# A change to a kernel

A Trainium2 kernel in Tile. Each change is traced through the code before it is run; then its result is given, and at the end why.

## The inputs

From the reference program:

~~~python
D_MODEL = 1024
BATCH = 1
SEQ = 256
DEPTH = 2
CTX_LEN = 256
GRID_W = 64
HEAD_DIM = 64
N_HEADS = 8
N_KV_HEADS = 2
GQA = N_HEADS // N_KV_HEADS
ATTN_WIDTH = N_HEADS * HEAD_DIM
KV_WIDTH = N_KV_HEADS * HEAD_DIM
WINDOW = 128
ATTN_BLOCK = 128
ATTN_SCALE = HEAD_DIM ** -0.5
ROPE_BASE = 10000.0
CONV_WIDTH = D_MODEL // 4
GM_WIDTH = D_MODEL // 4
GM_GROUPS = 4
GM_HEAD = GM_WIDTH // GM_GROUPS
CHUNK = 128
MIX_WIDTH = ATTN_WIDTH + CONV_WIDTH + GM_WIDTH
IN_WIDTH = ATTN_WIDTH + 2 * KV_WIDTH + 3 * CONV_WIDTH + 2 * GM_WIDTH
SPLIT_POINTS = (ATTN_WIDTH,
                ATTN_WIDTH + KV_WIDTH,
                ATTN_WIDTH + 2 * KV_WIDTH,
                ATTN_WIDTH + 2 * KV_WIDTH + CONV_WIDTH,
                ATTN_WIDTH + 2 * KV_WIDTH + 2 * CONV_WIDTH,
                ATTN_WIDTH + 2 * KV_WIDTH + 3 * CONV_WIDTH,
                ATTN_WIDTH + 2 * KV_WIDTH + 3 * CONV_WIDTH + GM_WIDTH)
N_GROUPS = 4
EXP_PER_GROUP = 8
TOP_K = 2
MOE_BLOCK = 128
def setup_inputs(seed=0):
    out = dict(first_inputs(seed))
    for name, value in second_inputs(seed + 1).items():
        if name != "x":
            out[name + "_2"] = value
    return out
def setup_inputs(seed=0):
    import zlib
    import numpy as np
    out = dict(_drawn_inputs(seed))
    spreads = {}
    factors = {'attn_sink': 8.0,
     'gm_bs': 5.396,
     'b_rg': 6.98,
     'b_re': 3.906,
     'swa_sinks_2': 8.0,
     'ssm_norm_w_2': 3.565,
     'norm_xq_w_2': 8.0,
     'norm_mem_w_2': 8.0}
    for name, (base, spread) in spreads.items():
        noise = np.random.default_rng([zlib.crc32(name.encode()), seed]).standard_normal(out[name].shape)
        drawn = base * np.exp(spread * noise) if base else spread * noise
        out[name] = __import__('jax').numpy.asarray(drawn.astype(out[name].dtype))
    for name, factor in factors.items():
        out[name] = (out[name] * factor).astype(out[name].dtype)
    return out
~~~

## The kernel

This version passes the check below. Parts that the changes do not touch are left out, as marked.

~~~python
import math
from collections import deque
from contextlib import ExitStack
import numpy as np
import concourse.bass as bass
import concourse.tile as tile
from concourse import mybir
from concourse.bass import ds
import concourse._compat as _compat
def _warn_once_fixed(msg, *args, **kwargs):
    pass
_compat.warn_once_per_call_stack = _warn_once_fixed
# ... lines 13 to 15 left out
BF = mybir.dt.bfloat16
I32 = mybir.dt.int32
AF = mybir.ActivationFunctionType
OP = mybir.AluOpType
AX = mybir.AxisListType
PSUM = bass.MemoryType.PSUM
DRAM = bass.MemoryType.DRAM
P = 128
D = 1024
KD = 8
S = 256
NEG = -1e30
ALPHA = 4.0 ** 0.25
# ... lines 29 to 39 stand in the diff
    while p < len(caps):
        c = caps[p]
        if c >= P:
            lists["b"] += [(P, [p], b) for b in range(0, c, P)]
            p += 1
        else:
            n = P // c
            assert caps[p:p + n] == [c] * n
            lists["m" if c == 64 else "s"].append((c, list(range(p, p + n)), 0))
            p += n
    groups, blocks, stages = [], [], []
    for i, pat in enumerate(order):
# ... lines 52 to 63 stand in the diff
    i = np.arange(P)
    out = {}
    ident = np.eye(P, dtype=f)
    tri = np.concatenate([(i[:, None] <= i[None, :]).astype(f), np.ones((P, 384), f)], 1)
    mA = np.where(i[None, :] > i[:, None], f(NEG), f(0))
    mB = np.where(i[None, :] < i[:, None], f(NEG), f(0))
    mC = np.where(i[None, :] <= i[:, None], f(NEG), f(0))
    sel2 = np.zeros((P, 2), f)
    for j in range(4):
        sel2[32 * j, 0] = 1
        sel2[32 * j + 1, 1] = 1
    iota = np.tile(np.arange(256, dtype=f), (P, 1))
# ... lines 76 to 82 stand in the diff
    out["cst_m"] = np.concatenate([mA, mB, mC, tri], 1)
    def rot(half):
        r = np.zeros((P, P), f)
        for k in range(P):
            if k % (2 * half) < half:
                r[k, k + half] = -1
            else:
                r[k, k - half] = 1
        return r.T.copy()
    dup = [np.zeros((P, P), f) for _ in range(2)]
# ... lines 93 to 95 left out
    freqs = (np.float32(10000.0) ** (-np.arange(16, dtype=f) / f(16))).astype(f)
    t = np.arange(S)
    row, colp = (t // 64).astype(f), (t % 64).astype(f)
    ang = np.zeros((P, S), f)
# ... lines 100 to 102 left out
    out["cst_1"] = np.concatenate([rot(16), dup[0], dup[1], np.cos(ang), np.sin(ang)], 1)
    inv = (f(1.0) / (f(10000.0) ** (np.arange(0, 64, 2, dtype=f) / f(64)))).astype(f)
    ang2 = np.zeros((P, S), f)
    for d in range(P):
        ang2[d] = t.astype(f) * inv[d % 32]
    out["cst_2"] = np.concatenate([rot(32), dup[0], dup[1], np.cos(ang2), np.sin(ang2)], 1)
# ... lines 109 to 111 left out
class Stream:
# ... lines 113 to 115 left out
        self.free = {}
        self.q, self.ready, self.n = deque(), deque(), 0
    def add(self, level, pool, slots):
        self.free[level] = deque((pool, f"ws{level}_{i}", level) for i in range(slots))
# ... lines 120 to 137 left out
    def get(self):
        assert self.ready, "stream empty"
        return self.ready.popleft()
    def done(self, units):
        for _, slot in units:
            self.free[slot[2]].append(slot)
        self.pump()
    def push_kn(self, src, ks, n, level=0):
# ... lines 146 to 160 left out
    def get_kn(self, ks, n):
        per = self.UNIT // n
        units, views = [], []
# ... lines 164 to 171 left out
        self.hi, self.lo = hi, lo
    def __getitem__(self, ix):
        return Pair(self.hi[ix], self.lo[ix])
class Kern:
# ... lines 176 to 180 left out
        self.modT, self.bada, self.plans = {}, {}, {}
    def rpool(self, name):
        return self.tc.tile_pool(name=name, bufs=1, side="right")
    def nm(self, s):
        self.uid += 1
        return f"{s}_{self.uid}"
    def ev(self, out, in_, scale=None, bias=None, eng=None):
        nc = self.nc
        n = in_.free_size()
        if eng is None:
            eng = "act" if self.ld["act"] <= self.ld["dve"] else "dve"
        self.ld[eng] += n + 150
        if eng == "act":
            if scale is None and bias is None:
                nc.scalar.copy(out, in_)
            else:
                nc.scalar.activation(out, in_, AF.Identity, scale=1.0 if scale is None else scale,
                                     bias=0.0 if bias is None else bias)
        else:
            if scale is None and bias is None:
                nc.vector.tensor_copy(out, in_)
            elif bias is None:
                nc.vector.tensor_scalar(out, in_, scale, None, op0=OP.mult)
            else:
                nc.vector.tensor_scalar(out, in_, scale, bias, op0=OP.mult, op1=OP.add)
    def pt(self, tag="mm", shape=None, dt=F32):
        return self.ps.tile(shape or [P, 512], dt, name=self.nm("ps" + tag), tag=tag,
                            bufs={"mm": 4, "t": 2, "s": 2}[tag])
    def mm(self, out, lhsT, rhs, start, stop):
        self.nc.tensor.matmul(out, lhsT, rhs, start=start, stop=stop)
# ... lines 211 to 214 left out
    def pair(self, pool, shape, name, bufs=1):
        return Pair(*(pool.tile(shape, F32R, name=self.nm(name + z), tag=name + z, bufs=bufs) for z in "hl"))
    def split(self, out, src, eng="dve", hi_eng="act"):
# ... lines 218 to 222 left out
        e.tensor_tensor(out.lo, src, out.hi.bitcast(F32), op=OP.subtract)
# ... lines 224 to 226 left out
    def get_split(self, n=256):
        ws = self.ws
# ... lines 229 to 233 left out
    def tr(self, out, in_):
        n = in_.shape[0]
        self.nc.tensor.transpose(out, in_, self.ident[0:n, 0:n])
    def setup(self, es):
        nc, tc = self.nc, self.tc
        a = self.a
        cp = es.enter_context(tc.tile_pool(name="const", bufs=1))
# ... lines 241 to 252 left out
        self.ident = take(128)
        self.sel2 = take(2)
        self.iota = take(256)
        self.rcol = take(4)
        self.w4 = take(4)
        self.w8 = take(8)
        self.col = take(2)
# ... lines 260 to 265 left out
        self.tri = cp.tile([P, 512], BF, name="trib")
# ... lines 267 to 275 left out
    def rows_to_cols(self, pool, src, n, name, queue=None):
# ... lines 277 to 279 left out
        ps = self.pt("s")
# ... lines 281 to 292 left out
    def ln_norm(self, pool, mv):
# ... lines 294 to 298 left out
        nb = pool.tile([P, 1], F32, name=self.nm("nb"), tag="nb", bufs=4)
# ... lines 300 to 306 left out
        ps = self.pt("s")
# ... lines 308 to 313 left out
    def push_ada(self, l, n0, n1, level=0):
        for n in range(n0, n1):
            self.ws.push_kn(self.a["w_ada"][l][:, n * 512:(n + 1) * 512], KD, 512, level)
# ... lines 317 to 323 left out
    def ada_chunk(self, l, n, pool):
        nc = self.nc
        ps = self.pt("mm")
        w, units = self.ws.get_kn(KD, 512)
        for k in range(KD):
            j = 32 * (k % 4)
            self.mm(ps[j:j + 32, :], self.cT[:, k, :], w[k], k < 4, k >= 4)
        self.ws.done(units)
        part = pool.tile([P, 512], F32, name=self.nm("part"), tag="part", bufs=1)
        self.ev(part, ps)
        pT = self.pt("s")
        for j in range(4):
            self.mm(pT[:, 2 * j:2 * j + 2], part[:, j * P:(j + 1) * P], self.sel2, True, True)
        nc.vector.tensor_tensor(self.modT[l][:, n // 2, (n % 2) * 4:(n % 2) * 4 + 4, :],
                                pT[:, 0:8].rearrange("p (k c) -> p k c", c=2),
                                self.bada[l][:, 4 * n:4 * n + 4][:, :, None].to_broadcast([P, 4, 2]), op=OP.add)
# ... lines 340 to 342 left out
        ps = self.pt("s")
# ... lines 344 to 375 left out
        ps = self.pt("mm")
# ... lines 377 to 380 left out
        ps = self.pt("mm")
# ... lines 382 to 391 left out
        nc.gpsimd.tensor_tensor(t1, t, C, op=OP.mult)
# ... lines 393 to 402 left out
        nm = sm("nm")
# ... lines 404 to 422 left out
    def gqa_attention(self, pool, qT, kdup, v, q0, keys, masks, sinkB, scale, out, gate=None):
# ... lines 424 to 429 left out
        for kv in range(2):
            PT = pool.tile([P, nk, 2, 2, P], F32, name=self.nm("PT"), tag="PT", bufs=1)
            for cc in range(2):
# ... lines 433 to 446 left out
                for g0 in range(0, nk, 2):
                    g1 = min(nk, g0 + 2)
                    tp = self.pt("t")
# ... lines 450 to 466 left out
    def block1_layer(self, l, acc, hT, fill, after):
        nc, tc, a = self.nc, self.tc, self.a
        last = l == 1
        NT = 2 if last else 4
        N = NT * P
        es = ExitStack()
        e2 = ExitStack()
        mp = e2.enter_context(tc.tile_pool(name=f"mix{l}", bufs=1))
# ... lines 475 to 489 left out
        lp = es.enter_context(self.rpool(f"lp{l}"))
        logits = lp.tile([P, NT, 36], F32, name=f"logits{l}")
        tok = self.pair(es.enter_context(self.rpool(f"tokp{l}")), [P, NT, D], f"tok{l}")
        G2 = lp.tile([P, 1 if last else 2, D], F32, name=f"G2_{l}")
# ... lines 494 to 509 left out
    def dense_in(self, l, last, NT, hT, fill, mixT):
        nc, tc, a = self.nc, self.tc, self.a
        N = NT * P
        pq = nc.scalar if last else nc.sync
        with ExitStack() as es:
# ... lines 515 to 518 left out
            C, Sn = c1[:, 384:640], c1[:, 640:896]
# ... lines 520 to 528 left out
            with self.rpool(f"att{l}") as ap_:
# ... lines 530 to 555 left out
                def ada():
                    for ll, n in todo.pop(0):
                        self.ada_chunk(ll, n, dp)
# ... lines 559 to 608 left out
                for c in range(2):
                    nc.scalar.activation(mixT[:, 6 + c, :], self.fm(w, c, hT, 0, N), AF.Gelu_apprx_tanh)
                ada()
# ... lines 612 to 615 left out
                for t in range(NT):
                    bs = dp.tile([P, 6], F32, name=self.nm("gbs"), tag="gbs", bufs=2)
                    nc.vector.bn_stats(bs, gv[:, t, :])
                    mv = dp.tile([P, 2], F32, name=self.nm("gmv"), tag="gmv", bufs=2)
                    nc.vector.bn_aggr(mv, bs)
# ... lines 621 to 623 left out
                    nc.vector.reciprocal(rs, sd)
                    nc.vector.tensor_scalar(gv[:, t, :], gv[:, t, :], mv[:, 0:1], rs, op0=OP.subtract, op1=OP.mult)
                for c in range(2):
                    ps = self.pt("mm")
                    for t in range(NT):
                        for h in range(2):
                            g = 2 * c + h
                            o = ps[64 * h:64 * h + 64, t * P:(t + 1) * P]
                            self.mm(o, gv[:, t, g * 64:(g + 1) * 64], gmT[:, g, :], True, False)
                            self.mm(o, self.ones[0:1, 0:64], gmb[0:1, g * P:(g + 1) * P], False, True)
                    nc.vector.tensor_tensor(mixT[:, 6 + c, :], mixT[:, 6 + c, :], ps[:, :N], op=OP.mult)
# ... lines 635 to 643 stand in the diff
        for i, chunks in enumerate(self.ADA[l]):
            if i == 0:
                self.push_cols(w, 0, 768, level)
            elif i >= n:
                self.push_cols(w, 768 + (i - n) * 256, 1024 + (i - n) * 256, level)
            for ll, m in chunks:
                self.push_ada(ll, m, m + 1, level)
        self.ws.push_kn(self.a["w_out"][l][:, 0:512], KD, 512, level)
    def dense_out(self, l, last, NT, acc, mixT, wr, br, lgc, lbc, logits, tok, G2):
        nc, tc, a = self.nc, self.tc, self.a
        who = (0, 0, 1, 1)[:NT]
        nw = 1 if last else 2
        mod = self.modT[l]
        with tc.tile_pool(name=f"dout{l}", bufs=1) as dp:
            G1 = dp.tile([P, nw, D], F32, name=f"G1_{l}")
            A = dp.tile([P, nw, D], F32, name=f"A_{l}")
            B = dp.tile([P, nw, D], F32, name=f"B_{l}")
# ... lines 661 to 678 left out
            def router_rows():
# ... lines 680 to 683 left out
                dg = dp.tile([n, n, 36], F32, name=f"lindg{l}")
# ... lines 685 to 694 left out
            for h in range(2):
                wo, units = self.ws.get_kn(KD, 512)
                c = slice(h * 512, (h + 1) * 512)
                for t in range(NT):
# ... lines 699 to 706 left out
                    tp = self.pt("t")
# ... lines 708 to 711 left out
                    pl = self.pt("s")
# ... lines 713 to 732 left out
    def dense_out_tail(self, l, t, dp, acc, st, A, B, lin, lg, lb, pl, logits, tok):
# ... lines 734 to 737 left out
        rs, nb = self.ln_norm(dp, mv)
# ... lines 739 to 743 left out
        nc.scalar.activation(z, z, AF.Identity, scale=rs, bias=nb)
        hx = dp.tile([P, D], F32, name=self.nm("hx"), tag="hx", bufs=2)
        for h in range(2):
            c = slice(h * 512, (h + 1) * 512)
            e = nc.gpsimd if h else nc.vector
            e.tensor_tensor(hx[:, c], z[:, c], A[:, c], op=OP.mult)
            e.tensor_tensor(hx[:, c], hx[:, c], B[:, c], op=OP.add)
            self.split(tok[:, t, c], hx[:, c])
        nc.gpsimd.tensor_tensor(z, z, lg, op=OP.mult)
        nc.gpsimd.tensor_tensor(z, z, lb, op=OP.add)
    def route(self, pool, lg, NT, M, gate):
        nc = self.nc
        n = [0]
        def tl(*shape):
            n[0] += 1
            return pool.tile([P] + list(shape), F32, name=self.nm("rt"), tag=f"rt{n[0]}", bufs=1)
        def first_max(vals, wts, k):
            m = tl(NT)
            nc.vector.reduce_max(m, vals, axis=AX.X)
            d = tl(NT, k)
            nc.vector.tensor_tensor(d, vals, m[:, :, None].to_broadcast([P, NT, k]), op=OP.subtract)
            v = tl(NT, k)
            nc.vector.scalar_tensor_tensor(v, d, 0.0, wts[:, None, :].to_broadcast([P, NT, k]),
                                           op0=OP.is_ge, op1=OP.mult)
            mm_ = tl(NT)
            nc.vector.reduce_max(mm_, v, axis=AX.X)
            oh = tl(NT, k)
            nc.vector.tensor_tensor(oh, v, mm_[:, :, None].to_broadcast([P, NT, k]), op=OP.is_equal)
# ... lines 772 to 781 stand in the diff
        el = tl(NT, 8)
        nc.vector.reduce_sum(el, es.rearrange("p t g e -> p t e g"), axis=AX.X)
        m1, _, oh1 = first_max(el, self.w8, 8)
# ... lines 785 to 817 stand in the diff
            self.mm(pin[0:32, i * P:N], Mb[:, i, :], self.tri[:, 0:N - i * P], i == 0, i == NT - 1)
            self.mm(pmt[0:32, i * P:(i + 1) * P], Mb[:, i, :], self.identb, True, True)
        MT = tl([32, N], "MT")
        nc.scalar.copy(MT, pmt[0:32, :N])
        posT = tl([32, N], "posT")
        nc.vector.tensor_tensor(posT, pin[0:32, :N], MT, op=OP.mult)
        nc.vector.tensor_scalar(posT, posT, -1.0, None, op0=OP.add)
        cnt = tl([32, 1], "cnt")
        nc.vector.tensor_copy(cnt, pin[0:32, N - 1:N])
        key = tl([32, 1], "key")
        nc.vector.tensor_scalar(key, cnt, 32.0, self.col[0:32, 0:1], op0=OP.mult, op1=OP.add)
        dg = tl([32, 32], "dg")
        nc.vector.tensor_scalar(dg, self.ident[0:32, 0:32], key, None, op0=OP.mult)
        pk = self.pt("s")
        self.mm(pk[0:32, 0:32], self.ones[0:32, 0:32], dg, True, True)
        gt = tl([32, 32], "gt")
        rank = tl([32, 1], "rank")
        nc.vector.tensor_scalar(gt, pk[0:32, 0:32], key, 0.0, op0=OP.is_gt, op1=OP.add, accum_out=rank)
        perm = tl([32, 32], "perm")
        nc.vector.tensor_scalar(perm, self.iota[0:32, 0:32], rank, None, op0=OP.is_equal)
        pr = self.pt("s")
        self.mm(pr[0:1, 0:32], self.col[0:32, 1:2], perm, True, True)
        self.mm(pr[0:1, 32:64], cnt, perm, True, True)
        idx = pool.tile([1, 32], I32, name=self.nm("idx"))
        nc.vector.tensor_copy(idx, pr[0:1, 0:32])
        ov = tl([1, 32], "ov")
        nc.vector.tensor_tensor(ov, pr[0:1, 32:64], self.cap[NT][0:1, :], op=OP.is_gt)
        om = tl([1, 1], "om")
# ... lines 846 to 851 stand in the diff
        gT = tl([32, N], "gT")
        nc.scalar.copy(gT, pg[0:32, :N])
        psn = self.pt("s")
        for i in range(NT):
            self.mm(psn[:, i * 32:(i + 1) * 32], posT[:, i * P:(i + 1) * P], perm, True, True)
            self.mm(psn[:, 256 + i * 32:256 + (i + 1) * 32], gT[:, i * P:(i + 1) * P], perm, True, True)
        pos = pool.tile([P, NT, NE], F32, name=self.nm("pos"))
        gs = pool.tile([P, NT, NE], F32, name=self.nm("gs"))
# ... lines 860 to 862 left out
        self.mm(pst[0:32, :N], perm, posT, True, True)
        posS = pool.tile([32, N], F32R, name=self.nm("posS"))
        nc.vector.tensor_copy(posS, pst[0:32, :N])
        permT = pool.tile([32, 32], F32, name=self.nm("permT"))
        ppt = self.pt("s")
        self.tr(ppt[0:32, 0:32], perm)
        nc.vector.tensor_copy(permT, ppt[0:32, 0:32])
        return dict(idx=idx, flag=flag, pos=pos, gs=gs, posS=posS, permT=permT)
    def units(self, NT, stages, groups, reg):
        for l, _, z, g in stages:
            w, ps_, base = groups[g]
            if base:
                continue
            src, ks, n = {"A": ("w1", 8, 512), "B": ("w3", 8, 512), "C": ("w2", 4, 1024)}[z]
            per = Stream.UNIT // n
            for k0 in range(0, ks, per):
                for p in ps_:
                    self.ws.push_ex(self.a[src][l], reg(p), k0, per, n)
    def static_units(self, l, NT):
        for h in range(2):
            if h:
                self.ws.push_kn(self.a["w_out"][l][:, 512:D], KD, 512, 1)
# ... lines 885 to 915 stand in the diff
        def reg(p):
            def get():
                if p not in regs:
# ... lines 919 to 927 stand in the diff
        A, B = self.aff = [self.cp.tile([P, KD, 2], F32, name=f"aff_{z}") for z in "ab"]
        lg, lb = (self.rows_to_cols(tp, a[n][0].rearrange("(k p) -> k p", p=P), KD, n) for n in ("ln2_g", "ln2_b"))
        nc.vector.tensor_tensor(A, mod[:, 1], lg[:, :, None].to_broadcast([P, KD, 2]), op=OP.mult)
        nc.vector.tensor_tensor(B, mod[:, 1], lb[:, :, None].to_broadcast([P, KD, 2]), op=OP.mult)
        nc.vector.tensor_tensor(B, B, mod[:, 0], op=OP.add)
    def after_experts(self, l):
        if l == 0:
            self.push_ada(1, 6, 8, 1)
            self.push_dense(1, 1)
# ... lines 937 to 947 stand in the diff
                gb = [groups[g] for g in blocks[b]]
                n = len(gb) * P
                G = T([P, NT, 512], "G", 1, F32R)
                pgate = self.pt("s")
                for i, (w, ps_, base) in enumerate(gb):
                    nj, p0 = len(ps_), ps_[0]
                    nc.vector.tensor_tensor(
                        G[:, :, i * P:(i + 1) * P].rearrange("p t (j w) -> p t j w", j=nj),
                        self.iota[:, base:base + w][:, None, None, :].to_broadcast([P, NT, nj, w]),
                        pl["pos"][:, :, p0:p0 + nj][:, :, :, None].to_broadcast([P, NT, nj, w]),
                        op=OP.is_equal)
                Gf = G.bitcast(F32)
                xq = []
                def step(q):
                    xt = T([P, 2, 512], "xT", 4)
                    for kk in range(2):
                        k = 2 * q + kk
                        ps = self.pt("t")
                        for t in range(NT):
                            for z, src in enumerate((tok.hi, tok.lo)):
                                self.mm(ps[:, :n], src[:, t, k * P:(k + 1) * P], G[:, t, :n],
                                        t == 0 and z == 0, t == NT - 1 and z == 1)
                        self.ev(xt[:, kk, :n], ps[:, :n])
                    xq.append(xt)
                def gates():
                    for i, (w, ps_, base) in enumerate(gb):
                        for t in range(NT):
                            for j, p in enumerate(ps_):
                                self.mm(pgate[w * j:w * (j + 1), i:i + 1],
                                        Gf[:, t, i * P + w * j:i * P + w * (j + 1)], pl["gs"][:, t, p:p + 1],
                                        t == 0, t == NT - 1)
                    gcol = T([P, 4], "gcol", 2)
# ... lines 980 to 1008 stand in the diff
                w, ps_, base = groups[g]
                if not base:
                    W[z, ps_[0], kh] = [self.ws.get() for _ in ps_]
                return W[z, ps_[0], kh]
# ... lines 1013 to 1024 stand in the diff
                i = blocks[b].index(g)
                s0 = i * P
                if b != nb:
                    for q in range(len(nxt["xq"]), 4):
                        nxt["step"](q)
                    gcol = nxt["gates"]()
                    cur, nb = nxt, b
                if z in "AB":
                    ps = self.pt("mm")
                    for k in range(KD):
                        if k % 4 == 0:
                            u = get(z, g, k // 4)
                        for j in range(nj):
                            self.mm(ps[w * j:w * (j + 1), :], cur["xq"][k // 2][:, k % 2, s0 + w * j:s0 + w * (j + 1)],
                                    u[j][0][:, (k % 4) * 512:(k % 4 + 1) * 512], k == 0, k == KD - 1)
                        if k % 4 == 3:
                            release(z, g, k // 4)
                    if z == "A":
                        sil[g] = T([P, 512], "sil", 5)
                        nc.scalar.activation(sil[g], ps, AF.Silu)
# ... lines 1045 to 1052 stand in the diff
                        if self.small:
                            with tc.issue_after(self.ws.last):
                                for _ in range(min(4, len(self.small))):
                                    self.small.popleft()()
                            if not self.small:
                                self.block2_prepare()
                    continue
                h_ = sil.pop(g)
                tp = self.pt("t")
                for f in range(4):
                    self.tr(tp[:, f * P:(f + 1) * P], h_[:, f * P:(f + 1) * P])
                hT = T([P, 4, P], "hT", 2)
                self.ev(hT.rearrange("p f s -> p (f s)"), tp)
                if not any(zz == "B" and bb == b for bb, zz, _ in stages[si:]) and b + 1 < len(blocks):
                    if not any(zz == "C" and bb == b and not any(z3 == "B" and b3 == b for b3, z3, _ in stages[x:])
                               for x, (bb, zz, _) in enumerate(stages[:si])):
                        nxt = prep(b + 1)
                    if len(nxt["xq"]) < 4:
                        nxt["step"](len(nxt["xq"]))
                yps = [self.pt("mm"), self.pt("mm")]
                for k in range(4):
                    if k % 2 == 0:
                        u = get(z, g, k // 2)
                    for h in range(2):
                        for j in range(nj):
                            self.mm(yps[h][w * j:w * (j + 1), :], hT[:, k, w * j:w * (j + 1)],
                                    u[j][0][:, (k % 2) * 1024 + h * 512:(k % 2) * 1024 + (h + 1) * 512],
                                    k == 0, k == 3)
# ... lines 1081 to 1098 stand in the diff
        with tc.tile_pool(name=f"fb{l}", bufs=1) as fp:
            with tc.If(fv > 0):
                T = lambda shape, tag, bufs=1: fp.tile(shape, F32, name=self.nm("fb" + tag), tag=tag, bufs=bufs)
                ov = T([P, NT, NE], "ov")
                nc.vector.tensor_tensor(ov, pl["pos"], self.cap[NT][:, None, :].to_broadcast([P, NT, NE]), op=OP.is_ge)
                nc.vector.tensor_tensor(ov, ov, pl["gs"], op=OP.mult)
                ovT = T([32, NT * P], "ovT")
                ps = self.pt("mm")
                for t in range(NT):
                    self.tr(ps[0:32, t * P:(t + 1) * P], ov[:, t, :])
                nc.vector.tensor_copy(ovT, ps[0:32, :NT * P])
                ps = self.pt("s")
                for t in range(NT):
                    self.mm(ps[:, t * 32:(t + 1) * 32], ovT[:, t * P:(t + 1) * P], pl["permT"], True, True)
                ove = T([P, NT, NE], "ove")
                nc.vector.tensor_copy(ove.rearrange("p t e -> p (t e)"), ps[:, :NT * 32])
                cur = T([P, 1], "cur")
                nc.vector.memset(cur, 0.0)
                with tc.For_i(0, NE, 1) as e:
                    col = T([P, NE], "col")
                    nc.vector.tensor_scalar(col, self.iota[:, 0:NE], cur, None, op0=OP.is_equal)
                    oe = T([P, NT, NE], "oe")
                    nc.vector.tensor_tensor(oe, ove, col[:, None, :].to_broadcast([P, NT, NE]), op=OP.mult)
                    g = T([P, NT], "g")
                    nc.vector.reduce_sum(g, oe, axis=AX.X)
# ... lines 1124 to 1129 left out
                    for t in range(NT):
                        hx = T([P, D], "hx")
                        nc.vector.tensor_tensor(hx, tok.hi.bitcast(F32)[:, t, :], tok.lo.bitcast(F32)[:, t, :], op=OP.add)
                        xT = T([P, KD, P], "xT")
# ... lines 1134 to 1138 left out
                        hp = []
# ... lines 1140 to 1144 left out
                        h_ = T([P, 512], f"h{t}")
# ... lines 1146 to 1149 left out
                    for t in range(NT):
                        h_ = wt["h", t]
                        tp = self.pt("t")
# ... lines 1153 to 1165 left out
    def ln_z(self, pool, r):
        rs, nb = self.ln_stats(pool, r)
        self.nc.scalar.activation(r, r, AF.Identity, scale=rs, bias=nb)
    def ln2(self, l, acc):
        nc, tc, a = self.nc, self.tc, self.a
        with tc.tile_pool(name=f"ln2_{l}", bufs=1) as dp:
# ... lines 1172 to 1194 left out
    def norm_T(self, hT, xs, ssq, wcol):
        nc = self.nc
        with self.rpool(self.nm("ntmp")) as tp:
            dg = []
            for t in range(2):
                rs = self.rms_recip(tp, ssq[t])
                d = tp.tile([P, P], F32, name=self.nm("dg"))
# ... lines 1202 to 1256 left out
    def log1p_exp_neg_abs(self, pool, x, shape):
        nc = self.nc
        T = lambda n: pool.tile(shape, F32, name=self.nm(n), tag=n, bufs=1)
        e, w, ln, mk = T("lpe"), T("lpw"), T("lpl"), T("lpm")
        nc.vector.scalar_tensor_tensor(e, x, -1.0, x, op0=OP.mult, op1=OP.max)
        nc.scalar.activation(e, e, AF.Exp, scale=-1.0)
# ... lines 1263 to 1272 left out
    def params2_load(self, sp):
# ... lines 1274 to 1279 left out
        for l in range(2):
# ... lines 1281 to 1283 left out
            for k, n in (("wmix", "norm_mix_w_2"), ("wxq", "norm_xq_w_2"), ("wssm", "ssm_norm_w_2"),
                         ("nmw", "norm_mem_w_2"), ("cw", "conv_w_2"), ("cbias", "conv_b_2")):
                src = a[n][l].rearrange("t (c p) -> (t c) p" if k == "cw" else "(k p) -> k p", p=P)
# ... lines 1287 to 1301 left out
            for par in range(2):
                src = a["d_skip_2"][l]
# ... lines 1304 to 1337 left out
    def gates2(self, l, hT, dp):
        nc, r = self.nc, self.prm[l]
        fd = dp.tile([P, 2, 24], F32, name=f"fd{l}")
        ps = self.pt("s")
# ... lines 1342 to 1345 left out
        ps = self.pt("s")
# ... lines 1347 to 1349 left out
        lp = self.log1p_exp_neg_abs(dp, fd, [P, 2, 24])
# ... lines 1351 to 1362 left out
        ps = self.pt("s")
# ... lines 1364 to 1371 left out
        ps = self.pt("s")
# ... lines 1373 to 1389 left out
    def block2_layer(self, l, xs, ssq, start):
        nc, tc = self.nc, self.tc
        r = self.prm[l]
        with ExitStack() as es:
            ma = es.enter_context(self.rpool(f"b2m{l}"))
            mixA = self.pair(ma, [P, 8, S], f"mixA{l}")
            with ExitStack() as e2:
# ... lines 1397 to 1402 left out
                gates = self.gates2(l, hT, dp)
                fx = eh.enter_context(self.rpool(f"fox{l}"))
                with tc.tile_pool(name=f"swa{l}", bufs=1) as sp:
# ... lines 1406 to 1408 left out
                sp = e2.enter_context(tc.tile_pool(name=f"ssm{l}", bufs=1))
                self.fox_attention(l, fo, gates[3], fx, mixA)
                zg, xT = self.ssm_proj(l, hT, sp)
# ... lines 1412 to 1422 left out
    def swa_proj(self, l, hT, dp):
        nc, r = self.nc, self.prm[l]
        R, C, Sn = r["R"], r["C"], r["Sn"]
# ... lines 1426 to 1442 left out
        ps = self.pt("t")
# ... lines 1444 to 1477 left out
    def fox_attention(self, l, fo, c3, dp, mixT):
# ... lines 1479 to 1481 left out
        for qb in range(2):
# ... lines 1483 to 1485 left out
            for c in range(4):
# ... lines 1487 to 1497 left out
                tp = self.pt("t")
# ... lines 1499 to 1510 left out
    def ssm_proj(self, l, hT, dp):
# ... lines 1512 to 1518 left out
        xT = dp.tile([P, 12, S], F32, name=f"xT{l}")
# ... lines 1520 to 1534 left out
    def ssm(self, l, zg, xT, gates, es, xs, mixA):
# ... lines 1536 to 1550 left out
        ps = self.pt("t")
# ... lines 1552 to 1559 left out
        ps = self.pt("t")
# ... lines 1561 to 1571 left out
        for c in range(8):
# ... lines 1573 to 1579 left out
            M = dp.tile([P, 2, 2, P], F32, name=self.nm("dM"), tag="dM", bufs=2)
# ... lines 1581 to 1621 left out
        nc.scalar.activation(rb, rb, AF.Sqrt, scale=1.0 / 1024, bias=self.epsc)
        nc.vector.reciprocal(rb, rb)
        return rb
    def mem_attention(self, l, xs, ssq):
        nc = self.nc
        mkT, mv = self.kv[l]
        with ExitStack() as es:
            if l == 0:
                kp = es.enter_context(self.tc.tile_pool(name="mem1", bufs=1))
                m1 = self.pair(kp, [P, KD, S], "memT1")
                self.mem_T(1, m1)
                self.kv.append((self.kx_es.enter_context(self.rpool("kvx")).tile([P, KD, S], F32, name="mkT1"), None))
# ... lines 1634 to 1644 left out
            for h in range(4):
# ... lines 1646 to 1653 left out
                tp = self.pt("t")
# ... lines 1655 to 1707 left out
def body(tc, a, stop=None):
    nc = tc.nc
    k = Kern(tc, a)
    with ExitStack() as es:
        k.dr = es.enter_context(tc.tile_pool(name="dr", bufs=1, space=DRAM))
        k.ps = es.enter_context(tc.tile_pool(name="ps", bufs=1, space=PSUM))
        wp = es.enter_context(tc.tile_pool(name="wp", bufs=1))
        k.ws = Stream(nc)
# ... lines 1716 to 1720 left out
        xp = es.enter_context(tc.tile_pool(name="xp", bufs=1))
        acc = [xp.tile([P, D], F32, name=f"xs{t}") for t in range(2)]
        ec = ExitStack()
        cp = ec.enter_context(tc.tile_pool(name="xc", bufs=1))
# ... lines 1725 to 1742 left out
        def after0():
# ... lines 1744 to 1746 left out
            with tc.tile_pool(name="aff", bufs=1) as tp:
# ... lines 1748 to 1790 left out
~~~

## The check

Each version is built for the chip and then run in the instruction-level simulator with its race detector on. The run must end, and the outputs must be finite and agree with the reference within bounds. A version can fail by a data race, a semaphore race, a deadlock, NaN or inf, wrong values, a read of memory that it has not written, or a refusal by the build. The simulator fills memory that was never written with NaN and refuses most reads of bytes that still belong to an earlier tile. Tile gives a tile its slot at its first write; tiles of one tag take their slots in the order in which the code first writes them, while other ready work may be reordered; a deadlock over slots is found when the kernel is built.

## Change 1, to the kernel above

~~~diff
--- before.py
+++ after.py
@@ -29,11 +29,10 @@
 LN_EPS = 1e-6
 EPS = 1e-6
 NE = 32
-NSTATIC = 1
 CAPS = {4: [128] * 6 + [64] * 14 + [32] * 12,
         2: [128, 256] + [128] * 4 + [64] * 6 + [32] * 20}
-ORDER = {4: ("bs", "bmmb", "smbm", "mbsm", "bm"),
-         2: ("bs", "bbsm", "sbm", "sbm", "bsb")}
+ORDER = {4: ("b", "sbmm", "bmsb", "mbsm", "mbm"),
+         2: ("b", "bbsm", "sbsm", "bsm", "bsb")}
 def make_plan(caps, order):
     lists = {"b": [], "m": [], "s": []}
     p = 0
@@ -52,12 +51,8 @@
         ids = list(range(len(groups), len(groups) + len(pat)))
         groups += [lists[ch].pop(0) for ch in pat]
         blocks.append(ids)
-        seq = [(z, g) for z in "ABC" for g in ids]
-        if i == 0:
-            a, b = ids
-            seq = [("A", a), ("B", a), ("A", b), ("C", a), ("B", b), ("C", b)]
-        stages += [(i, z, g) for z, g in seq]
-    assert not any(lists.values())
+        stages += [(i, z, g) for z in "ABC" for g in ids]
+    assert not any(lists.values()) and groups[0] == (P, [0], 0) and blocks[0] == [0]
     return groups, blocks, stages
 def constants():
     f = np.float32
@@ -76,7 +71,7 @@
     rcol = np.stack([i, i % 64, i % 32, i + 128], 1).astype(f)
     w4 = np.tile(np.array([4, 3, 2, 1], f), (P, 1))
     w8 = np.tile(np.arange(8, 0, -1).astype(f), (P, 1))
-    col = np.stack([31 - i + np.where(i < NSTATIC, 1 << 20, 0), i], 1).astype(f)
+    col = np.stack([31 - i + np.where(i < 1, 1 << 20, 0), i], 1).astype(f)
     cap4 = np.tile(np.array(CAPS[4], f), (P, 1))
     cap2 = np.tile(np.array(CAPS[2], f), (P, 1))
     out["cst_a"] = np.concatenate([ident, sel2, iota, rcol, w4, w8, col, cap4, cap2], 1)
@@ -635,9 +630,8 @@
                 ada()
     ADA = {0: [[(0, 4), (0, 5)], [(0, 6)], [(0, 7)], [], [(0, 8)], [(0, 9)], [], [], [], []],
            1: [[(1, 4)], [(1, 5), (1, 8)], [(1, 9)], [], [], [], [], []]}
-    ADA_OUT = {0: [[(0, 10), (0, 11)], [(1, 3)], [], [], []],
+    ADA_OUT = {0: [[(0, 10), (0, 11)], [(1, 0), (1, 1)], [(1, 2)], [(1, 3)], []],
                1: [[(1, 10), (1, 11)], [], []]}
-    ADA_RT = {0: [[(1, 0)], [(1, 1)], [(1, 2)]], 1: [[], [], []]}
     def push_dense(self, l, level):
         w = self.a["w_in"][l]
         n = len(self.ADA[l]) - 5
@@ -772,10 +766,6 @@
             return m, d, oh
         g = lg[:, :, 0:4]
         _, dg, ohg = first_max(g, self.w4, 4)
-        nc.scalar.activation(dg, dg, AF.Exp)
-        pg = tl(NT)
-        nc.vector.reduce_sum(pg, dg, axis=AX.X)
-        nc.vector.reciprocal(pg, pg)
         es = tl(NT, 4, 8)
         nc.vector.tensor_tensor(es, lg[:, :, 4:36].rearrange("p t (g e) -> p t g e", g=4),
                                 ohg[:, :, :, None].to_broadcast([P, NT, 4, 8]), op=OP.mult)
@@ -785,33 +775,37 @@
         el2 = tl(NT, 8)
         nc.vector.scalar_tensor_tensor(el2, oh1, -1e30, el, op0=OP.mult, op1=OP.add)
         m2, _, oh2 = first_max(el2, self.w8, 8)
-        e2 = tl(NT)
-        nc.vector.tensor_tensor(e2, m2, m1, op=OP.subtract)
-        nc.scalar.activation(e2, e2, AF.Exp)
-        g1 = tl(NT)
-        nc.vector.tensor_scalar(g1, e2, 1.0, None, op0=OP.add)
-        nc.vector.reciprocal(g1, g1)
-        nc.vector.tensor_tensor(g1, g1, pg, op=OP.mult)
-        g2 = tl(NT)
-        nc.vector.tensor_tensor(g2, g1, e2, op=OP.mult)
         m8 = tl(NT, 8)
         nc.vector.tensor_tensor(m8, oh1, oh2, op=OP.add)
-        b8 = lambda x: x[:, :, None].to_broadcast([P, NT, 8])
-        nc.vector.tensor_tensor(oh1, oh1, b8(g1), op=OP.mult)
-        nc.vector.tensor_tensor(oh2, oh2, b8(g2), op=OP.mult)
-        nc.vector.tensor_tensor(oh1, oh1, oh2, op=OP.add)
         og = ohg[:, :, :, None].to_broadcast([P, NT, 4, 8])
         v4 = lambda x: x.rearrange("p t (g e) -> p t g e", g=4)
         nc.vector.tensor_tensor(v4(M), og, m8[:, :, None, :].to_broadcast([P, NT, 4, 8]), op=OP.mult)
-        nc.vector.tensor_tensor(v4(gate), og, oh1[:, :, None, :].to_broadcast([P, NT, 4, 8]), op=OP.mult)
-    def plan(self, pool, rp, NT, M, gate):
+        def gates():
+            nc.scalar.activation(dg, dg, AF.Exp)
+            pg = tl(NT)
+            nc.vector.reduce_sum(pg, dg, axis=AX.X)
+            nc.vector.reciprocal(pg, pg)
+            e2 = tl(NT)
+            nc.vector.tensor_tensor(e2, m2, m1, op=OP.subtract)
+            nc.scalar.activation(e2, e2, AF.Exp)
+            g1 = tl(NT)
+            nc.vector.tensor_scalar(g1, e2, 1.0, None, op0=OP.add)
+            nc.vector.reciprocal(g1, g1)
+            nc.vector.tensor_tensor(g1, g1, pg, op=OP.mult)
+            g2 = tl(NT)
+            nc.vector.tensor_tensor(g2, g1, e2, op=OP.mult)
+            b8 = lambda x: x[:, :, None].to_broadcast([P, NT, 8])
+            nc.vector.tensor_tensor(oh1, oh1, b8(g1), op=OP.mult)
+            nc.vector.tensor_tensor(oh2, oh2, b8(g2), op=OP.mult)
+            nc.vector.tensor_tensor(oh1, oh1, oh2, op=OP.add)
+            nc.vector.tensor_tensor(v4(gate), og, oh1[:, :, None, :].to_broadcast([P, NT, 4, 8]), op=OP.mult)
+        return gates
+    def plan(self, pool, rp, NT, Mb, gate, gates):
         nc = self.nc
         N = NT * P
         r = {}
         def tl(shape, name, dt=F32, p=rp):
             return p.tile(shape, dt, name=self.nm(name))
-        Mb = tl([P, NT, NE], "Mb", BF)
-        nc.vector.tensor_copy(Mb, M)
         pin = self.pt("mm")
         pmt = self.pt("mm")
         for i in range(NT):
@@ -846,6 +840,7 @@
         nc.vector.reduce_max(om, ov, axis=AX.X)
         flag = pool.tile([1, 1], I32, name=self.nm("flag"))
         nc.vector.tensor_copy(flag, om)
+        gates()
         pg = self.pt("mm")
         for i in range(NT):
             self.mm(pg[0:32, i * P:(i + 1) * P], gate[:, i, :], self.ident, True, True)
@@ -885,31 +880,20 @@
             for chunks in self.ADA_OUT[l][h:] if h else self.ADA_OUT[l][:1]:
                 for ll, n in chunks:
                     self.push_ada(ll, n, n + 1, 1)
-        for chunks in self.ADA_RT[l]:
-            for ll, n in chunks:
-                self.push_ada(ll, n, n + 1, 1)
         groups, blocks, stages = self.plans[NT] = make_plan(CAPS[NT], ORDER[NT])
-        n = 0
-        while all(p < NSTATIC for p in groups[stages[n][2]][1]):
-            n += 1
-        self.nstatic = n
-        self.units(NT, [(l, *x) for x in stages[:n]], groups, lambda p: lambda: p)
+        self.units(NT, [(l, *x) for x in stages[:3]], groups, lambda p: lambda: p)
     def moe(self, l, NT, lp, tok, logits, acc, G2):
         nc, tc, a = self.nc, self.tc, self.a
         groups, blocks, stages = self.plans[NT]
         with (self.rpool if NT == 2 else lambda n: tc.tile_pool(name=n, bufs=1))(f"rt{l}") as rp:
             M = rp.tile([P, NT, NE], F32, name=f"M{l}")
             gate = rp.tile([P, NT, NE], F32, name=f"gate{l}")
-            def ada(i):
-                for ll, n in self.ADA_RT[l][i]:
-                    self.ada_chunk(ll, n, rp)
-            ada(0)
-            self.route(rp, logits, NT, M, gate)
-            ada(1)
-            pl = self.plan(lp, rp, NT, M, gate)
-            ada(2)
-            if l == 0:
-                self.affine(rp)
+            gates = self.route(rp, logits, NT, M, gate)
+            Mb = rp.tile([P, NT, NE], BF, name=f"Mb{l}")
+            nc.vector.tensor_copy(Mb, M)
+            G, xT = self.gather0(rp, NT, M, Mb, tok)
+            pl = self.plan(lp, rp, NT, Mb, gate, gates)
+            self.expert0(rp, NT, pl, G, xT, gate, acc, G2)
         self.fallback(l, NT, pl, tok, acc, G2)
         idx = pl["idx"]
         regs = {}
@@ -919,9 +903,72 @@
                     regs[p] = nc.sync.value_load(idx[0:1, p:p + 1], min_val=0, max_val=NE - 1)
                 return regs[p]
             return get
-        self.units(NT, [(l, *x) for x in stages[self.nstatic:]], groups, reg)
+        self.units(NT, [(l, *x) for x in stages[3:]], groups, reg)
         self.after_experts(l)
         self.moe_main(l, NT, pl, tok, acc, G2)
+    def gather0(self, rp, NT, M, Mb, tok):
+        nc = self.nc
+        ps = self.pt("s")
+        for t in range(NT):
+            for i in range(t + 1):
+                self.mm(ps[:, t:t + 1], self.tri[:, 0:P] if i == t else self.tri[:, P:2 * P], Mb[:, i, 0:1],
+                        i == 0, i == t)
+        q = rp.tile([P, NT], F32, name=self.nm("pos0"))
+        nc.vector.tensor_tensor(q, ps[:, :NT], M[:, :, 0], op=OP.mult)
+        G = rp.tile([P, NT, P], F32R, name=self.nm("G0"))
+        nc.vector.tensor_tensor(G, self.iota[:, 1:P + 1][:, None, :].to_broadcast([P, NT, P]),
+                                q[:, :, None].to_broadcast([P, NT, P]), op=OP.is_equal)
+        xT = rp.tile([P, KD, P], F32, name=self.nm("xT0"))
+        for h in range(2):
+            c = slice(h * 512, (h + 1) * 512)
+            ps = self.pt("t")
+            for t in range(NT):
+                for z, src in enumerate((tok.hi, tok.lo)):
+                    self.mm(ps, G[:, t, :], src[:, t, c], t == 0 and z == 0, t == NT - 1 and z == 1)
+            x = rp.tile([P, 512], F32, name=self.nm("xg0"))
+            self.ev(x, ps)
+            ps = self.pt("t")
+            for k in range(4):
+                self.tr(ps[:, k * P:(k + 1) * P], x[:, k * P:(k + 1) * P])
+            self.ev(xT[:, 4 * h:4 * h + 4, :].rearrange("p k s -> p (k s)"), ps)
+        return G, xT
+    def expert0(self, rp, NT, pl, G, xT, gate, acc, G2):
+        nc = self.nc
+        T = lambda shape, tag, bufs, dt=F32: rp.tile(shape, dt, name=self.nm(tag), tag=tag, bufs=bufs)
+        hp = []
+        for z in "AB":
+            ps = self.pt("mm")
+            for k in range(KD):
+                if k % 4 == 0:
+                    u = self.ws.get()
+                self.mm(ps, xT[:, k, :], u[0][:, (k % 4) * 512:(k % 4 + 1) * 512], k == 0, k == KD - 1)
+                if k % 4 == 3:
+                    self.ws.done([u])
+            hp.append(ps)
+        h_ = rp.tile([P, 512], F32, name=self.nm("sil0"))
+        nc.scalar.activation(h_, hp[0], AF.Silu)
+        nc.vector.tensor_tensor(h_, h_, hp[1], op=OP.mult)
+        tp = self.pt("t")
+        for f in range(4):
+            self.tr(tp[:, f * P:(f + 1) * P], h_[:, f * P:(f + 1) * P])
+        hT = rp.tile([P, 4, P], F32, name=self.nm("hT0"))
+        self.ev(hT.rearrange("p f s -> p (f s)"), tp)
+        yps = [self.pt("mm"), self.pt("mm")]
+        for k in range(4):
+            if k % 2 == 0:
+                u = self.ws.get()
+            for h in range(2):
+                self.mm(yps[h], hT[:, k, :], u[0][:, (k % 2) * 1024 + h * 512:(k % 2) * 1024 + (h + 1) * 512],
+                        k == 0, k == 3)
+            if k % 2 == 1:
+                self.ws.done([u])
+        pg = self.pt("s")
+        Gf = G.bitcast(F32)
+        for t in range(NT):
+            self.mm(pg[:, 0:1], Gf[:, t, :], gate[:, t, 0:1], t == 0, t == NT - 1)
+        gcol = rp.tile([P, 1], F32, name=self.nm("gcol0"))
+        nc.vector.tensor_copy(gcol, pg[:, 0:1])
+        self.scatter(T, NT, pl, acc, G2, 0, *self.gated(T, yps, gcol))
     def affine(self, tp):
         nc, a = self.nc, self.a
         mod = self.modT[1]
@@ -937,11 +984,46 @@
         else:
             for i in range(2):
                 self.push_block2(i)
+    def gated(self, T, yps, gc):
+        nc = self.nc
+        yh, yl = [], []
+        for h in range(2):
+            a_ = T([P, 512], f"yh{h}", 1, F32R)
+            nc.scalar.activation(a_, yps[h], AF.Copy, scale=gc)
+            b_ = T([P, 512], f"yl{h}", 1, F32R)
+            nc.vector.scalar_tensor_tensor(b_, yps[h], gc, a_.bitcast(F32), op0=OP.mult, op1=OP.subtract)
+            yh.append(a_)
+            yl.append(b_)
+        return yh, yl
+    def scatter(self, T, NT, pl, acc, G2, g, yh, yl, end=None):
+        nc = self.nc
+        N = NT * P
+        w, ps_, base = self.plans[NT][0][g]
+        nj, p0 = len(ps_), ps_[0]
+        sel = T([32, nj, w], "sel", 2, F32R)
+        nc.gpsimd.tensor_copy(sel, self.ident[0:32, p0:p0 + nj][:, :, None].to_broadcast([32, nj, w]))
+        pp = self.pt("s")
+        self.mm(pp[:, :N], sel.rearrange("p j w -> p (j w)"), pl["posS"], True, True)
+        Sm = T([P, N], "S", 1, F32R)
+        ci = {128: 0, 64: 1, 32: 2}[w] if not base else 3
+        nc.vector.tensor_scalar(Sm, pp[:, :N], self.rcol[:, ci:ci + 1], None, op0=OP.is_equal)
+        for t in range(NT):
+            for h in range(2):
+                c = slice(h * 512, (h + 1) * 512)
+                ps = self.pt("mm")
+                self.mm(ps, Sm[:, t * P:(t + 1) * P], yh[h], True, False)
+                self.mm(ps, Sm[:, t * P:(t + 1) * P], yl[h], False, True)
+                y = T([P, 512], "yg", 3 if NT == 4 else 2)
+                nc.vector.tensor_tensor(y, ps, G2[:, (0, 0, 1, 1)[t], c], op=OP.mult)
+                e = nc.gpsimd if h or not end else nc.vector
+                e.tensor_tensor(acc[t][:, c], acc[t][:, c], y, op=OP.add)
+            if end and t % 2:
+                end(t - 1)
+                end(t)
     def moe_main(self, l, NT, pl, tok, acc, G2):
         nc, tc = self.nc, self.tc
         N = NT * P
         groups, blocks, stages = self.plans[NT]
-        who = (0, 0, 1, 1)[:NT]
         with tc.tile_pool(name=f"moe{l}", bufs=1) as mp:
             T = lambda shape, tag, bufs, dt=F32: mp.tile(shape, dt, name=self.nm(tag), tag=tag, bufs=bufs)
             def prep(b):
@@ -980,29 +1062,6 @@
                     nc.vector.tensor_copy(gcol[:, :len(gb)], pgate[:, :len(gb)])
                     return gcol
                 return dict(xq=xq, step=step, gates=gates)
-            def scatter(g, yh, yl, end=None):
-                w, ps_, base = groups[g]
-                nj, p0 = len(ps_), ps_[0]
-                sel = T([32, nj, w], "sel", 2, F32R)
-                nc.gpsimd.tensor_copy(sel, self.ident[0:32, p0:p0 + nj][:, :, None].to_broadcast([32, nj, w]))
-                pp = self.pt("s")
-                self.mm(pp[:, :N], sel.rearrange("p j w -> p (j w)"), pl["posS"], True, True)
-                Sm = T([P, N], "S", 1, F32R)
-                ci = {128: 0, 64: 1, 32: 2}[w] if not base else 3
-                nc.vector.tensor_scalar(Sm, pp[:, :N], self.rcol[:, ci:ci + 1], None, op0=OP.is_equal)
-                for t in range(NT):
-                    for h in range(2):
-                        c = slice(h * 512, (h + 1) * 512)
-                        ps = self.pt("mm")
-                        self.mm(ps, Sm[:, t * P:(t + 1) * P], yh[h], True, False)
-                        self.mm(ps, Sm[:, t * P:(t + 1) * P], yl[h], False, True)
-                        y = T([P, 512], "yg", 3 if NT == 4 else 2)
-                        nc.vector.tensor_tensor(y, ps, G2[:, who[t], c], op=OP.mult)
-                        e = nc.gpsimd if h or not end else nc.vector
-                        e.tensor_tensor(acc[t][:, c], acc[t][:, c], y, op=OP.add)
-                    if end and t % 2:
-                        end(t - 1)
-                        end(t)
             W, sil, hTs = {}, {}, {}
             shared = [g + 1 < len(groups) and groups[g + 1][1] == groups[g][1] for g in range(len(groups))]
             def get(z, g, kh):
@@ -1013,12 +1072,13 @@
             def release(z, g, kh):
                 if not shared[g]:
                     self.ws.done(W.pop((z, groups[g][1][0], kh)))
-            cur = prep(0)
+            late = None
+            cur = prep(1)
             for q in range(4):
                 cur["step"](q)
             gcol = cur["gates"]()
-            late = None
-            nb = 0
+            nb = 1
+            stages = stages[3:]
             for si, (b, z, g) in enumerate(stages):
                 w, ps_, base = groups[g]
                 nj = len(ps_)
@@ -1045,8 +1105,10 @@
                     else:
                         nc.vector.tensor_tensor(sil[g], sil[g], ps, op=OP.mult)
                     if late is not None:
-                        scatter(*late)
+                        self.scatter(T, NT, pl, acc, G2, *late)
                         late = None
+                    if l == 0 and si == 6:
+                        self.affine(mp)
                     if l:
                         if si == 0:
                             self.params2_load(self.sp2)
@@ -1081,18 +1143,9 @@
                     if k % 2 == 1:
                         release(z, g, k // 2)
                 if late is not None:
-                    scatter(*late)
-                yh, yl = [], []
-                gc = gcol[:, i:i + 1]
-                for h in range(2):
-                    a_ = T([P, 512], f"yh{h}", 1, F32R)
-                    nc.scalar.activation(a_, yps[h], AF.Copy, scale=gc)
-                    b_ = T([P, 512], f"yl{h}", 1, F32R)
-                    nc.vector.scalar_tensor_tensor(b_, yps[h], gc, a_.bitcast(F32), op0=OP.mult, op1=OP.subtract)
-                    yh.append(a_)
-                    yl.append(b_)
-                late = (g, yh, yl)
-            scatter(*late, end=lambda t: self.ln_z(mp, acc[t]))
+                    self.scatter(T, NT, pl, acc, G2, *late)
+                late = (g, *self.gated(T, yps, gcol[:, i:i + 1]))
+            self.scatter(T, NT, pl, acc, G2, *late, end=lambda t: self.ln_z(mp, acc[t]))
     def fallback(self, l, NT, pl, tok, acc, G2):
         nc, tc, a = self.nc, self.tc, self.a
         fv = nc.values_load(pl["flag"][0:1, 0:1], min_val=0, max_val=1)
~~~

### Trace

1. Hunks in diff order.
- `NSTATIC` goes; new `ORDER`, block 0 is "b".
- `make_plan`: plain A, B, C order, extra assert.
- `col`: literal 1.
- `ADA_OUT[0]` absorbs (1,0)..(1,2); `ADA_RT` goes.
- `route`: gate arithmetic deferred into the closure `gates` (tiles `rt*`).
- `plan` receives `Mb` and calls `gates()` before `pg`.
- `static_units` pushes `stages[:3]`.
- `moe`: new `gather0` and `expert0` in pool `rp`; dynamic units from `stages[3:]`; PSUM tags `s`, `t`, `mm`.
- `gated` and `scatter` become methods.
- `moe_main` starts at block 1; `affine(mp)` runs at `si == 6`.

2. Do the orders use up the lists?
- NT=4: the caps give 6 b, 14/2 = 7 m, 12/4 = 3 s. The order has b 1+1+2+1+1 = 6, m 2+1+2+2 = 7, s 1+1+1 = 3.
- NT=2: the caps give b 1+2+4 = 7, m 3, s 5. The order has b 1+2+1+1+2 = 7, m 3, s 1+2+1+1 = 5.
- `groups[0]` is `(128, [0], 0)`, so the assert holds.
- For NT=2, position 1 (bases 0 and 128) is groups 1 and 2, the "bb" of "bbsm". They are adjacent, as `shared` requires.

3. Do the ADA chunks keep their stream order? `static_units` pushes entry 0, the second half of `w_out`, then entries 1 onward: (1,0), (1,1), (1,2), (1,3). The lists keep lengths 5 and 3, which is 1+NT. The consuming calls in `dense_out` are left out. Each of the four chunks still appears once, and all lie in `dense_out`, before `moe`. So `modT[1][:, 0:2]` is written before `affine` reads `mod[:, 0]` and `mod[:, 1]`.

4. Does deferring `gates()` read something stale?
- `m8 = oh1 + oh2` and `M` are traced in `route`, before the closure overwrites `oh1` and `oh2`. Tile tracks that write-after-read.
- `dg` is last read unexponentiated inside `first_max`.
- The counter `n` continues, so the tags stay unique and `rp` is still open.
- `gate` is written by the last line of `gates()`. Its readers are `pg` on the next lines and `expert0` later.
- `gather0` reads only `M` and `Mb`, and `Mb` is filled by `tensor_copy(Mb, M)` just ahead of it.

5. Counts in `gather0`, one `s` bank.
- t=0: i=0, triangular `tri[:, 0:P]`, start and stop, column 0.
- t=1: i=0 with ones `tri[:, P:2P]` and start, then i=1 triangular with stop, column 1.
- t=3: three ones matmuls, then the triangular one.

Does a later start damage an earlier column? The Trainium skill, PSUM — Partial Sum Buffer, says a first matmul clears the bank's written-bits and leaves the data. Its warning concerns two groups open at once. Here column t has stopped before column t+1 starts, and the Trainium skill, TensorE: Matmul & The Clock Gate, says matmuls start and end in program order. Both operands are bf16 in SBUF and the output is fp32. `tri[k, m] = k <= m` yields the inclusive count.

6. Do the gather and scatter slots agree?
- `q = count * M`, and `G[p, t, s] = (s + 1 == q)`, so the slot is count − 1. Unrouted tokens have q = 0 and match nothing in `iota[1:129]`.
- `plan` forms `posT = pin * MT − 1`, also count − 1.
- `scatter` with g=0 has w=128, nj=1, p0=0, ci=0, and compares row 0 of `posS` with `rcol` = partition index.
- Sorted position 0 is expert 0, because `col` adds `1 << 20` to its key. The largest other key is 32·512+30.
- Tokens with a count above 128 match no slot in either matrix. `fallback` takes them through `pos >= cap`, with cap 128.

The three agree at the boundary.

7. Shapes of the gather. `mm(ps, G[:, t, :], src[:, t, c])` contracts over tokens and gives [128 slots, 512], one bank, with both operands F32R. There is one start (t=0, z=0) and one stop. `x` is fully written. Four fp32 transposes fill the second `t` tile, which is copied into `xT[:, 4h:4h+4, :]`. For h=0, 1 that covers k 0..7 as [feature, slot], the lhsT layout `expert0` uses. Tag `t` has 2 slots and each tile is evacuated before two more are written. Empty slots hold zeros, silu(0)·0 is 0, and their gate is 0.

8. Weight units for `expert0`. The indexing `(k % 4) * 512` and `(k % 2) * 1024` gives 2 units each for A, B and C, so 6 units pushed by `stages[:3]`. `expert0` makes 2+2+2 `get` calls in the same order, each followed by `done`. At most one unit is held at a time. The static push grows from 4 to 6 units while three ADA chunks move ahead of it. `pump` and `push_ex` are left out. The dynamic push covers `stages[3:]`, and `moe_main` slices the same way.

9. Can the `mm` tag (4 slots) deadlock?
- `plan` finishes the reads of `pin`, `pmt`, `pg` and `pst` without needing later tiles.
- `expert0` holds `hp[0]` and `hp[1]`, freed by Silu and the multiply, then two `yps`.
- `gated` reads `yps` and needs only `gcol`, which comes through an `s` tile that is free by then.
- `scatter` takes one `s` tile and rotating `mm` tiles; two slots are free even while `yps` live.
- ScalarE and VectorE both read `yps[h]`, but `b_` consumes `a_`, which orders them. The Silu and the multiply read different banks.
- The VectorE lines take one PSUM tensor input each, and GpSimd touches only `sel`, `self.ident`, `acc` and `y` in SBUF.

No cycle forms.

10. `moe_main` loop, NT=4.
- `prep(1)` runs with `nb = 1`; si 0–3 are A and si 4–7 are B of "sbmm".
- si=6 is a B stage, so the `affine` line inside the A/B branch is reached once. No `s` tile is live there: `pgate` was copied out, and the next one is first written at the block change.
- si=8 is the first C and calls `prep(2)`, which defines `nxt` before `b != nb` at si=12.
- `late` is None at si=8 and is guarded.
- For NT=2, the three-group block "bsm" makes 3 steps, and `range(len(nxt["xq"]), 4)` adds the fourth.
- The last block skips `prep`.
- `G2[:, (0,0,1,1)[t]]` is index 0 for NT=2, inside its size of 1.
- For l=1, the A/B stages fall from 30 to 28, draining up to 4 items of `self.small` each. The length of `self.small` is left out.

11. Space. `rp` gains, per partition at NT=4: G0 2, xT0 4, xg0 4, sil0 2, hT0 2, yh/yl 8, S 2, sel 1 and yg 6, about 31 KiB, and loses `part` (2 KiB). It closes before `mp` opens. `mp` holds G 8, xT 16, sil 10, hT 4, yh/yl 8, yg 6, S 2 and sel 1, about 55 KiB, more than `rp` with its plan tiles. `mp` gains only the small `affine` tiles. The full total cannot be formed from the printed lines.

12. Weighing. No printed line yields a fault. The riskiest new access is the per-column accumulation in `gather0`, closed by `i == 0, i == t` finishing each group before the next start. Next comes the slot match, closed by `iota[:, 1:P + 1]` against `posT − 1`. The residual risks are a build refusal for space in `mp`, then stream or slot trouble in the omitted `dense_out` calls. The version is expected to pass.

Verdict before the run: it passes the check (chance of passing: 82 in 100).

### Result

The version passed the check.

## Why change 1 passed

A near version deadlocked:

~~~text
DeadlockException: Deadlock detected!
Tile psmm_484_2531 (needed by I-2526, BassTileConditionalBlock from kernel.py::1150) is waiting for a slot of tag 'mm' of pool 'ps' (bufs=4); only 2 of that tag's slots are held (by psmm_479_2492, psmm_480_2493), but this control-flow block can't start until as many are free as its body uses.
If the tiles on a line above must be live at the same time, raise bufs= for their tag or give some of them another tag.
  line 1837, in kernel: with tile.TileContext(nc, schedule_with_timeline_sim=True) as tc:
~~~

From that version to this one (the hunks that bear on the fault; 5 others are left out):

~~~diff
--- before.py
+++ after.py
@@ -895,5 +894,5 @@
             G, xT = self.gather0(rp, NT, M, Mb, tok)
             pl = self.plan(lp, rp, NT, Mb, gate, gates)
-            yps = self.expert0(rp, NT, G, xT, gate, gcol)
+            self.expert0(rp, NT, pl, G, xT, gate, acc, G2)
         self.fallback(l, NT, pl, tok, acc, G2)
         idx = pl["idx"]
@@ -907,5 +906,5 @@
         self.units(NT, [(l, *x) for x in stages[3:]], groups, reg)
         self.after_experts(l)
-        self.moe_main(l, NT, pl, tok, acc, G2, yps, gcol)
+        self.moe_main(l, NT, pl, tok, acc, G2)
     def gather0(self, rp, NT, M, Mb, tok):
         nc = self.nc
@@ -967,6 +967,7 @@
         for t in range(NT):
             self.mm(pg[:, 0:1], Gf[:, t, :], gate[:, t, 0:1], t == 0, t == NT - 1)
+        gcol = rp.tile([P, 1], F32, name=self.nm("gcol0"))
         nc.vector.tensor_copy(gcol, pg[:, 0:1])
-        return yps
+        self.scatter(T, NT, pl, acc, G2, 0, *self.gated(T, yps, gcol))
     def affine(self, tp):
         nc, a = self.nc, self.a
@@ -984,9 +985,44 @@
             for i in range(2):
                 self.push_block2(i)
-    def moe_main(self, l, NT, pl, tok, acc, G2, yps, gcol):
+    def gated(self, T, yps, gc):
+        nc = self.nc
+        yh, yl = [], []
+        for h in range(2):
+            a_ = T([P, 512], f"yh{h}", 1, F32R)
+            nc.scalar.activation(a_, yps[h], AF.Copy, scale=gc)
+            b_ = T([P, 512], f"yl{h}", 1, F32R)
+            nc.vector.scalar_tensor_tensor(b_, yps[h], gc, a_.bitcast(F32), op0=OP.mult, op1=OP.subtract)
+            yh.append(a_)
+            yl.append(b_)
+        return yh, yl
+    def scatter(self, T, NT, pl, acc, G2, g, yh, yl, end=None):
+        nc = self.nc
+        N = NT * P
+        w, ps_, base = self.plans[NT][0][g]
+        nj, p0 = len(ps_), ps_[0]
+        sel = T([32, nj, w], "sel", 2, F32R)
+        nc.gpsimd.tensor_copy(sel, self.ident[0:32, p0:p0 + nj][:, :, None].to_broadcast([32, nj, w]))
+        pp = self.pt("s")
+        self.mm(pp[:, :N], sel.rearrange("p j w -> p (j w)"), pl["posS"], True, True)
+        Sm = T([P, N], "S", 1, F32R)
+        ci = {128: 0, 64: 1, 32: 2}[w] if not base else 3
+        nc.vector.tensor_scalar(Sm, pp[:, :N], self.rcol[:, ci:ci + 1], None, op0=OP.is_equal)
+        for t in range(NT):
+            for h in range(2):
+                c = slice(h * 512, (h + 1) * 512)
+                ps = self.pt("mm")
+                self.mm(ps, Sm[:, t * P:(t + 1) * P], yh[h], True, False)
+                self.mm(ps, Sm[:, t * P:(t + 1) * P], yl[h], False, True)
+                y = T([P, 512], "yg", 3 if NT == 4 else 2)
+                nc.vector.tensor_tensor(y, ps, G2[:, (0, 0, 1, 1)[t], c], op=OP.mult)
+                e = nc.gpsimd if h or not end else nc.vector
+                e.tensor_tensor(acc[t][:, c], acc[t][:, c], y, op=OP.add)
+            if end and t % 2:
+                end(t - 1)
+                end(t)
+    def moe_main(self, l, NT, pl, tok, acc, G2):
         nc, tc = self.nc, self.tc
         N = NT * P
         groups, blocks, stages = self.plans[NT]
-        who = (0, 0, 1, 1)[:NT]
         with tc.tile_pool(name=f"moe{l}", bufs=1) as mp:
             T = lambda shape, tag, bufs, dt=F32: mp.tile(shape, dt, name=self.nm(tag), tag=tag, bufs=bufs)
@@ -1060,15 +1073,5 @@
                 if not shared[g]:
                     self.ws.done(W.pop((z, groups[g][1][0], kh)))
-            def gated(yps, gc):
-                yh, yl = [], []
-                for h in range(2):
-                    a_ = T([P, 512], f"yh{h}", 1, F32R)
-                    nc.scalar.activation(a_, yps[h], AF.Copy, scale=gc)
-                    b_ = T([P, 512], f"yl{h}", 1, F32R)
-                    nc.vector.scalar_tensor_tensor(b_, yps[h], gc, a_.bitcast(F32), op0=OP.mult, op1=OP.subtract)
-                    yh.append(a_)
-                    yl.append(b_)
-                return yh, yl
-            late = (0, *gated(yps, gcol))
+            late = None
             cur = prep(1)
             for q in range(4):
~~~

The easiest place to break was the lifetime of the two `yps` tiles that `expert0` takes from tag `mm` (`bufs` 4), because `self.fallback(...)` follows at once with `tc.If(fv > 0)`. The deciding rule comes from the message: a control-flow block cannot start until as many slots of the tag are free as its body uses.

The near version ended `expert0` with `return yps` and first read those tiles in `moe_main`, at `late = (0, *gated(yps, gcol))`, after `fallback`. Two slots stayed held across the conditional, leaving 4 − 2 = 2 free. The message shows 2 held, by `psmm_479_2492` and `psmm_480_2493`, which are the two `yps`, the only `mm` tiles that version leaves unread at the block, and `psmm_484_2531`, needed by I-2526, the `BassTileConditionalBlock`, waiting for a slot. Their readers come after the block in the code, and the message shows that here neither side could move. How many `mm` slots the body uses is in left-out lines; the message implies more than two.

The protecting line is `self.scatter(T, NT, pl, acc, G2, 0, *self.gated(T, yps, gcol))` at the end of `expert0`. `gated` drains both `yps` into SBUF, and every `mm` tile in `scatter` is read by its multiply, so no `mm` tile crosses `fallback`. The pass is a simulator result; the chip is not run.

The trace in hindsight. Step 9 decided it: `gated` reads `yps` inside `expert0`, so the `mm` slots free. It never tested the conditional block in `fallback`, the real hazard, and step 12 ranked the `gather0` accumulation riskiest instead.

Step 8 is false in "three ADA chunks move ahead of it": the old `static_units` already pushed the three `ADA_RT` chunks before `self.units`, so they only moved ahead of chunk (1,3). The verdict does not depend on it.

Steps 3, 8, 10 and 11 rested on left-out lines: the `dense_out` calls, `pump`, the length of `self.small`, the space total. The pass settles those for the build and the simulator.

To carry over. When work is moved ahead of a `tc.If` block, list the PSUM tiles of each tag still unread at the block and check that their last readers come before it or that the tag's remaining slots are enough for the body (if not, raise `bufs=` or give some tiles another tag), since, as the message puts it, the block can't start until as many are free as its body uses.
